# A change to a kernel

A Trainium2 kernel in Tile. Each change is traced through the code before it is run; then its result is given, and at the end why.

## The inputs

From the reference program:

~~~python
D_MODEL = 1024
BATCH = 1
SEQ = 1024
DEPTH = 1
D_MIX = D_MODEL
SB_HEAD_DIM = 64
SB_WIDTH = D_MIX // 2
SB_HEADS = SB_WIDTH // SB_HEAD_DIM
GDN_HEAD_DIM = 128
GDN_WIDTH = D_MIX - SB_WIDTH
GDN_HEADS = GDN_WIDTH // GDN_HEAD_DIM
CONV_WIDTH = 4
CHUNK = 64
BLOCK_Q = 128
EPS = 1e-6
IN_SPLITS = (SB_WIDTH, SB_WIDTH, SB_WIDTH, SB_WIDTH,
             GDN_WIDTH, GDN_WIDTH, GDN_WIDTH, GDN_WIDTH,
             GDN_HEADS, GDN_HEADS)
D_IN = sum(IN_SPLITS)
kernel_name = "hybrid_stickbreak_gated_deltanet_block"
_drawn_inputs = setup_inputs
def setup_inputs(seed: int = 0) -> dict:
    key = jax.random.key(seed)
    ks = jax.random.split(key, 10)
    f32 = jnp.float32
    x = jax.random.normal(ks[0], (BATCH, SEQ, D_MODEL), f32)
    norm1_w = 1.0 + 0.02 * jax.random.normal(ks[1], (DEPTH, D_MODEL), f32)
    w_in = jax.random.normal(ks[2], (DEPTH, D_MODEL, D_IN), f32) * D_MODEL ** -0.5
    sb_norm_w = 1.0 + 0.02 * jax.random.normal(ks[3], (DEPTH, SB_HEAD_DIM), f32)
    gdn_conv_w = jax.random.normal(ks[4], (DEPTH, CONV_WIDTH, 3 * GDN_WIDTH), f32) * CONV_WIDTH ** -0.5
    gdn_A_log = jnp.log(jax.random.uniform(ks[5], (DEPTH, GDN_HEADS), f32, 1.0, 16.0))
    dt = jnp.exp(jax.random.uniform(ks[6], (DEPTH, GDN_HEADS), f32, float(np.log(1e-3)), float(np.log(1e-1))))
    gdn_dt_bias = dt + jnp.log(-jnp.expm1(-dt))
    gdn_norm_w = 1.0 + 0.02 * jax.random.normal(ks[7], (DEPTH, GDN_HEAD_DIM), f32)
    w_out = jax.random.normal(ks[8], (DEPTH, D_MIX, D_MODEL), f32) * D_MIX ** -0.5
    final_norm_w = 1.0 + 0.02 * jax.random.normal(ks[9], (D_MODEL,), f32)
    return {"x": x, "norm1_w": norm1_w, "w_in": w_in, "sb_norm_w": sb_norm_w,
            "gdn_conv_w": gdn_conv_w, "gdn_A_log": gdn_A_log, "gdn_dt_bias": gdn_dt_bias,
            "gdn_norm_w": gdn_norm_w, "w_out": w_out, "final_norm_w": final_norm_w}
def setup_inputs(seed=0):
    import zlib
    import numpy as np
    out = dict(_drawn_inputs(seed))
    spreads = {}
    factors = {'norm1_w': 3.154, 'sb_norm_w': 6.45, 'gdn_norm_w': 7.69, 'final_norm_w': 2.846}
    for name, (base, spread) in spreads.items():
        noise = np.random.default_rng([zlib.crc32(name.encode()), seed]).standard_normal(out[name].shape)
        drawn = base * np.exp(spread * noise) if base else spread * noise
        out[name] = __import__('jax').numpy.asarray(drawn.astype(out[name].dtype))
    for name, factor in factors.items():
        out[name] = (out[name] * factor).astype(out[name].dtype)
    return out
~~~

## The kernel

This version passes the check below. Parts that the changes do not touch are left out, as marked.

~~~python
import heapq
from contextlib import ExitStack
import numpy as np
import concourse.bass as bass
import concourse.tile as tile
from concourse import mybir
from concourse.masks import make_identity
F32 = mybir.dt.float32
F32R = mybir.dt.float32r
I32 = mybir.dt.int32
AF = mybir.ActivationFunctionType
ALU = mybir.AluOpType
AX = mybir.AxisListType
P = 128
T = 1024
D = 1024
NB = T // P
NK = D // P
SBH = 8
SBD = 64
GH = 4
EPS = 1e-6
ORDER = "G0 v1 k0 G1 k1 G2 k2 G3 k3 z4 z5 z6 z7 z0 z1 z2 z3".split()
LOADS = "k0 k1 x0 k2 x1 x2 k3 x3 x4 k4 x5 k5 x6 x7 k6 k7 c0 c1 c2 c3 s c4 c5 c6 c7".split()
WINDOWS = 3
OUT_WEIGHTS, DELTA, WEIGHTS, BANK, WINDOW, OUTPUT, RESULT, DECAYS = -1, 0, 2, 5, 10, 12, 20, 25
SAME = 130
HOPS = {"A": 145, "G": 75, "P": 197, "V": 130, "S": 900}
TO_PE = 70
SLACK = 450
GAP = "gap"
PORT = 60
def _rsqrt(V, pool, y, a, n, tag):
    u = pool.tile([P, n], F32, tag=tag, name=tag) if pool else tag
    V.tensor_scalar(y.bitcast(I32), a.bitcast(I32), -0.5, float(0x5F3759DF), ALU.mult, ALU.add)
    for _ in range(3):
        V.scalar_tensor_tensor(u, y, -0.5, y, ALU.mult, ALU.mult)
        V.tensor_tensor(u, u, a, ALU.mult)
        r = V.scalar_tensor_tensor(y, u, 1.5, y, ALU.add, ALU.mult)
    return r
class Op:
    def __init__(self, eng, ins, cost, prio, seq, table):
        self.eng, self.ins, self.cost, self.prio, self.seq, self.table = eng, ins, cost, prio, seq, table
        self.waits, self.ready, self.end, self.users, self.followers, self.begun = 0, 0.0, None, [], [], False
        self.port = self.late = False
class Region:
    def __init__(self, shape, space, before):
        self.free = int(np.prod(shape[1:]))
        self.space = space
        n = 1 if space == bass.MemoryType.PSUM else 4 * self.free if space == "SB" else -(-self.free * shape[0] // 16)
        self.writer = np.full(n, -1, np.int64)
        self.mark = np.zeros(n, bool)
        self.reads, self.ops, self.before, self.prev, self.open = [], [], before, None, False
# ... lines 54 to 69 left out
    def idle(self, now):
        return not self.open and all(o.end is not None and o.end <= now for o in self.ops)
class Pool:
    def __init__(self, ck, pool, space="SB", before=()):
        self.ck, self.pool, self.space, self.before = ck, pool, space, list(before)
        self.slots, self.all, self.last = {}, [], {}
    def tile(self, shape, dtype, name, tag=None, bufs=1):
        if tag is None:
            t = self.pool.tile(shape, dtype, name=name)
        else:
            t = self.pool.tile(shape, dtype, tag=tag, bufs=bufs, name=name)
        key = tag or name
        slots = self.slots.setdefault(key, [])
        before = list(self.before)
        if len(slots) == bufs:
            old = next((r for r in slots if r.idle(self.ck.now)), None) or next(r for r in slots if not r.open)
            slots.remove(old)
            before += old.ops
        r = Region(shape, self.space, before)
        r.prev = self.last.get(key)
        self.last[key] = r
        slots.append(r)
        self.all.append(r)
        self.ck.regions[t.tensor.name] = r
        return t
    def room(self, tag, bufs):
        slots = self.slots.get(tag, ())
        return len(slots) < bufs or any(r.idle(self.ck.now) for r in slots)
    def ops(self):
        return [o for r in self.all for o in r.ops]
class Fixed:
    def __init__(self, ck, nc, places):
        self.ck, self.nc, self.count = ck, nc, 0
        self.slots, self.at = {}, {}
        for tag, (size, bufs) in places.items():
            at = -(-nc.sbuf_base // 32) * 32
            nc.alloc_sbuf_tensor(f"fixed_{tag}", [P, size * bufs // 4], F32)
            self.slots[tag] = [(at + size * n, None) for n in range(bufs)]
    def tile(self, shape, dtype, name, tag):
        slots = self.slots[tag]
        at, old = next((s for s in slots if s[1] is None or s[1].idle(self.ck.now)), slots[0])
        slots.remove((at, old))
        r = Region(shape, "SB", old.ops if old else ())
        r.prev = old
        slots.append((at, r))
        return self.place(shape, dtype, name, at, r)
    def room(self, tag):
        return any(r is None or r.idle(self.ck.now) for _, r in self.slots[tag])
    def place(self, shape, dtype, name, at, r):
        self.count += 1
        t = self.nc.alloc_sbuf_tensor_at(f"{name}f{self.count}", shape, dtype, offset=at).ap()
        self.at[t.tensor.name] = at
        self.ck.regions[t.tensor.name] = r
        return t
    def words(self, t, name):
        n = t.tensor.name
        return self.place(list(t.shape), F32R, name, self.at[n], self.ck.regions[n])
class Model:
    def __init__(self, engines):
        self.now, self.events, self.seq = 0.0, [], 0
        self.regions = {}
        self.heads = {e: [] for e in "VAGS"}
        self.busy = {e: False for e in "VAGS"}
        self.order = {e: [] for e in "VAGS"}
        self.pe, self.pe_busy, self.pe_began, self.table, self.dma = [], False, 0.0, None, 0.0
        self.prio, self.pe_rows = 0, 128
        self.held = {"V": 0.0, "G": 0.0}
        for e, real in engines.items():
            setattr(self, e, Recorder(self, e, real))
    def hold(self, *tiles):
        for t in tiles:
            self.regions[t.tensor.name].open = True
    def free(self, *tiles):
        for t in tiles:
            self.regions[t.tensor.name].open = False
    def at(self, t, f, *args):
        self.seq += 1
        heapq.heappush(self.events, (t, self.seq, f, args))
    def advance(self):
        t, _, f, args = heapq.heappop(self.events)
        self.now = max(self.now, t)
        f(*args)
# ... lines 152 to 212 left out
    def hop(self, d, op):
        return SAME if d.eng == op.eng != "S" else HOPS[d.eng] + (TO_PE if op.eng == "P" else 0)
    def begin(self, op):
        op.begun = True
        for u in op.followers:
            self.wake(u, self.now)
    def wake(self, u, t):
        u.waits -= 1
        u.ready = max(u.ready, t)
        if not u.waits:
            if u.eng != "P":
                self.at(max(self.now, u.ready), self.arrive, u)
            elif u is self.pe[0]:
                self.pull()
    def finish(self, op):
        op.end = self.now
        for u in op.users:
            self.wake(u, op.end + self.hop(op, u))
        self.at(op.end + HOPS[op.eng] + TO_PE + SLACK, lambda: None)
    def arrive(self, op):
        if op.late:
            op.late = False
            return
        heapq.heappush(self.heads[op.eng], (op.prio, op.seq, op))
        if not self.busy[op.eng]:
            self.start(op.eng)
# ... lines 239 to 259 left out
    def done(self, op):
        self.busy[op.eng] = False
        if op.eng != "S":
            self.finish(op)
        self.start(op.eng)
    def pull(self):
        if self.pe and not self.pe_busy and not self.pe[0].waits:
            op = self.pe[0]
            self.pe_busy = True
            self.begin(op)
            at = max(self.now, op.ready, self.pe_began + op.load)
            self.pe_began = at
            if op.rows != self.pe_rows:
                at += 150
                self.pe_rows = op.rows
            self.at(at + op.cost, self.pe_done)
    def pe_done(self):
        op = self.pe.pop(0)
        self.pe_busy = False
        self.finish(op)
        self.pull()
def rows(ap):
    return next(n for n in (32, 64, 128) if ap.shape[0] <= n)
class Recorder:
    def __init__(self, model, eng, real):
        self.model, self.eng, self.real = model, eng, real
# ... lines 286 to 302 left out
def shares(eng, name, outs, inputs):
    n = sum(ap.space != bass.MemoryType.PSUM and np.prod(ap.shape[1:]) > 1 for ap in inputs)
    if eng == "V" and name in ("tensor_scalar", "tensor_copy") and outs[0].space != bass.MemoryType.PSUM and outs[0].shape[-1] % 2 == 0:
        n += 1
    return eng == "G" and n > 0 or eng == "V" and n > 1
def contiguous(ap):
    n = 1
    for s, m in ap.ap[::-1][:-1] if ap.space != bass.MemoryType.DRAM else ap.ap[::-1]:
        if s != n and m > 1:
            break
        n *= m
    return 4 * n
# ... lines 315 to 345 left out
    def __init__(self, gen, prio, other):
        self.gen, self.prio, self.other = gen, prio, other
        self.waits, self.gate, self.gap = [], None, False
    def ready(self, ck):
        if self.gate and not self.gate():
            return False
        return all(o.end is not None and o.end + HOPS[o.eng] + TO_PE + SLACK <= ck.now for o in self.waits)
def interleave(ck, room, streams):
    while streams:
        now = []
        if not ck.pe:
            free = room()
            now = [s for s in streams if (free or s.prio >= 100) and s.ready(ck)]
        if not now:
            if not ck.events:
                raise RuntimeError("streams wait for each other")
            ck.advance()
            continue
        s = min(now, key=lambda q: (q.gap, q.prio))
        for q in streams:
            q.gap = False
        s.gate, s.waits = None, []
        ck.prio = s.other
        try:
            r = next(s.gen)
        except StopIteration:
            streams.remove(s)
            continue
        if callable(r):
            s.gate = r
        elif r == GAP:
            s.gap = True
        elif isinstance(r, Stream):
            streams.append(r)
        elif r is not None:
            s.waits = r if isinstance(r, list) else [r]
    while ck.events:
        ck.advance()
def block(tc, xT_d, x_d, n1_d, wE_d, wQ_d, wC_d, conv_d, alog_d, dtb_d, mixw_d, wo_d, fnw_d, out_d):
    nc = tc.nc
    ck = Model({"V": nc.vector, "A": nc.scalar, "G": nc.gpsimd, "P": nc.tensor, "S": nc.sync})
    V, A, G, TE, S = ck.V, ck.A, ck.G, ck.P, ck.S
    with ExitStack() as top:
        top.enter_context(tc.manual_schedule(engines={mybir.EngineType.PE}))
        def open_pool(name, space="SB", ctx=top, before=(), **kw):
            if space != "SB":
                kw["space"] = getattr(bass.MemoryType, space)
            return Pool(ck, ctx.enter_context(tc.tile_pool(name=name, bufs=1, **kw)), space, before)
# ... lines 394 to 397 left out
        def pst(tag, bufs):
            return ps.tile([P, 512], F32, tag=tag, bufs=bufs, name=tag)
# ... lines 400 to 403 left out
        stepr = cst.tile([P, 512], F32R, name="step")
# ... lines 405 to 407 left out
        conv = cst.tile([P, 12, 4], F32, name="conv")
        mixw = cst.tile([P, NK], F32, name="mixw")
        rstd = cst.tile([P, NB], F32, name="rstd")
        rs8 = cst.tile([P, NB], F32, name="rs8")
        ns8 = cst.tile([P, NB], F32, name="ns8")
        half = cst.tile([P, SBH], F32, name="half")
        V.memset(half, -0.5)
        root = cst.tile([P, 4], F32, name="root")
        V.memset(root, 0.5)
        def rsqrt(y, a, n):
            return G.tensor_tensor(y, a, half[:, 0:n], ALU.pow)
        eye = fx.tile([P, P], F32, "eye", "sg0")
# ... lines 420 to 422 left out
        rsg = cst.tile([P, GH, NB], F32, name="rsg")
        gsc = {n: cst.tile([P, GH, NB], F32, name=n) for n in ("beta", "cum", "eg", "neg", "egl", "kd")}
        qk_s = dr.tile([8, 2, P, T], F32R, name="qk_s")
        v_s = dr.tile([NB, P, SBH, 2, SBD], F32R, name="v_s")
        gate_s = dr.tile([NK, P, T], F32, name="gate_s")
        g_s = dr.tile([GH, 3, P, T], F32, name="g_s")
        o_s = dr.tile([NB, P, 512], F32, name="o_s")
        og_s = dr.tile([NB, P, GH, P], F32, name="og_s")
        rs_s = dr.tile([NB, P], F32, name="rs_s")
        cum_s = dr.tile([2, GH, NB, P], F32, name="cum_s")
        dt_s = dr.tile([GH, 2, P, 4, P], F32, name="dt_s")
        xd0 = dr.tile([16, 16], F32, name="xd0")
        xds = [dr.tile([32 * 1024 + 528], F32, name=f"xd{i}") for i in range(2)]
        at_ = open_pool("att", side="right")
        proj_ctx = top.enter_context(ExitStack())
        pr = open_pool("pr", side="right")
        px = open_pool("px", ctx=proj_ctx, side="right")
        xh = px.tile([P, NK, T], F32R, name="xh")
        xl = px.tile([P, NK, T], F32R, name="xl")
        s0_ctx = top.enter_context(ExitStack())
        s0 = open_pool("s0", ctx=s0_ctx)
        n1 = s0.tile([P, 24], F32, name="n1")[:, 0:NK]
        rbc = s0.tile([P, T], F32, name="rbc")
        def turned(tp, parts):
            ck.hold(tp)
            for u, a in enumerate(parts):
                if a.dtype == F32R:
                    TE.transpose(tp[:, u * P:(u + 1) * P].bitcast(F32R), a, idr)
                else:
                    TE.transpose(tp[:, u * P:(u + 1) * P], a, ident)
            ck.free(tp)
            yield from ()
        class Columns:
            def __init__(self, e):
                self.e, self.raw, self.hl = e, [], []
            def load(self):
                ck.prio, prio = WEIGHTS, ck.prio
                for u in range(2):
                    r = pr.tile([P, 512], F32, tag="wer", bufs=2, name="wer")
                    S.dma_start(r, wE_d[self.e, :, u * 512:u * 512 + 512])
                    self.raw.append(r)
                ck.prio = prio
            def split(self):
                ck.prio, prio = WEIGHTS, ck.prio
                r = self.raw[len(self.hl)]
                h = pr.tile([P, 4, P], F32R, tag="weh", bufs=3, name="weh")
                l = pr.tile([P, 4, P], F32R, tag="wel", bufs=3, name="wel")
                hf = h.rearrange("p k e -> p (k e)")
                A.activation(hf, r, AF.Copy)
                G.tensor_tensor(l.rearrange("p k e -> p (k e)"), r, hf.bitcast(F32), ALU.subtract)
                self.hl.append((h, l))
                ck.prio = prio
        def mm3(out, lh, ll, rh, rl, start, stop):
            TE.matmul(out, lh, rh, start=start, stop=False)
            TE.matmul(out, lh, rl, start=False, stop=False)
            TE.matmul(out, ll, rh, start=False, stop=stop)
        def later(op, first):
            if not first.begun:
                first.followers.append(op)
                op.late = op.late or not op.waits
                op.waits += 1
        def q_evac(pt, i, half):
            hs = slice(half * 512, (half + 1) * 512)
            j = 2 * i + half
            apart = j in (1, 3, 5)
            if apart:
                pool, tags, bufs = ((at_, ("ah", "al"), 2), (pr, ("kt", "kt"), 2))[j % 4 // 2]
                hi, lo = [pool.tile([P, 512], F32R, tag=tag, bufs=bufs, name="xq") for tag in tags]
            else:
                t = s0.tile([P, 2, 512], F32R, tag="xr", bufs=5, name="xq")
                hi, lo = t[:, 0, :], t[:, 1, :]
            A.activation(hi, pt, AF.Copy)
            V.tensor_tensor(lo, pt, hi.bitcast(F32), ALU.subtract)
            ck.prio, prio = 1, ck.prio
            if apart:
                later(S.dma_start(qk_s[i, 0, :, hs].bitcast(F32), hi.bitcast(F32)), scale)
                later(S.dma_start(qk_s[i, 1, :, hs].bitcast(F32), lo.bitcast(F32)), scale)
            else:
                later(S.dma_start(qk_s[i, :, :, hs].rearrange("a p t -> p a t").bitcast(F32), t.bitcast(F32)), scale)
            ck.prio = prio
        chl = []
        for tag, bufs in (("kh", 1), ("kl", 1), ("q2", 1), ("v2a", 1), ("sg2", 1), ("cc", 2), ("cc", 2), ("sg3", 1)):
            if tag[0] == "s":
                chl.append(fx.tile([P, 2, 520], F32R, "chl", tag))
            else:
                t = at_.tile([P, 1040 + (48 if tag == "kl" else 0)], F32R, tag=tag, bufs=bufs, name="chl")
                chl.append(t[:, 0:1040].rearrange("p (a e) -> p a e", a=2))
        sm = fx.tile([P, 768], F32, "sm", "sg1")
# ... lines 511 to 518 left out
        nc.scalar.dma_start(n1, n1_d)
        A.activation(rs8, half, AF.Copy)
        for _ in range(7):
            TE.matmul(qp[7][:, 0:P], ident, ident, start=True, stop=True)
        raw, loads = [], {}
        for k in range(NK):
            w = s0.tile([P, 512], F32, tag="wcr", bufs=6, name="wq")
            wh = s0.tile([P, 512], F32R, tag="wqh", bufs=2, name="wqh")
            wl = s0.tile([P, 512], F32R, tag="wql", bufs=2, name="wql")
            xr = fx.tile([P, T], F32, f"xr{k}", "kq") if k < 4 else s0.tile([P, T], F32, name=f"xr{k}")
            raw.append(xr)
            lows = []
            for part, u, n in (("w", 0, 1), ("x", 0, 1)) if k else (("x", 0, 2), ("w", 0, 2), ("w", 1, 2), ("x", 1, 2)):
                size = (T if part == "x" else 512) // n
                es = slice(u * size, (u + 1) * size)
                if part == "w":
# ... lines 535 to 537 left out
                    else:
                        A.activation(wh[:, es], w[:, es], AF.Copy)
                    lows.append(V.tensor_tensor(wl[:, es], w[:, es], wh[:, es].bitcast(F32), ALU.subtract))
                else:
                    dma = S.dma_start(xr[:, es], xT_d[k * P:(k + 1) * P, es])
                    A.activation(xh[:, k, es], xr[:, es], AF.Copy, scale=n1[:, k:k + 1])
                    split = [xr[:, es], n1[:, k:k + 1], xh[:, k, es].bitcast(F32), ALU.mult, ALU.subtract]
                    if k or u:
                        V.scalar_tensor_tensor(xl[:, k, es], *split)
# ... lines 547 to 559 left out
            for pair in ((0, 2), (4, 6), (1, 3), (5, 7)):
                for a, (lw, rx) in enumerate(((wh, xh), (wl, xh), (wh, xl))):
                    for j in pair:
                        TE.matmul(qp[j], lw[:, (j // 2) * P:(j // 2) * P + P], rx[:, 0, (j % 2) * 512:(j % 2) * 512 + 512], start=a == 0, stop=False)
        ck.prio = 0.2
        for b in range(NB):
            xr = s0.tile([P, T], F32, tag="xr", bufs=5, name="xr")
            loads[f"x{b}"] = [S.dma_start(xr, x_d[b * P:(b + 1) * P, :])]
            A.activation(xr, xr, AF.Square, accum_out=ssx[:, b:b + 1])
        ck.prio = -0.5
        V.tensor_scalar(ssx, ssx, 1.0 / D, EPS, ALU.mult, ALU.add)
        _rsqrt(V, None, rstd, ssx, NB, ux)
        V.tensor_copy(rcol[:, 0:NB], rstd)
# ... lines 573 to 576 left out
        ck.prio = 0.4
        for b in range(NB):
            wc = s0.tile([P, 520], F32, tag="wcr", bufs=6, name="wcr")
            loads[f"c{b}"] = [S.dma_start(wc, wC_d[:, b, :])]
            A.activation(chl[b][:, 0, :], wc, AF.Copy)
            (V if b < 2 else G).tensor_tensor(chl[b][:, 1, :], wc, chl[b][:, 0, :].bitcast(F32), ALU.subtract)
        loads["s"] = [scale]
# ... lines 584 to 586 left out
        ck.prio = 0.6
# ... lines 588 to 591 left out
        ck.prio = 0.3
        for j in range(8):
            q_evac(qp[j], j // 2, j % 2)
        ck.prio = 3
# ... lines 596 to 599 left out
        ck.prio = 0
        def first(f, *args, bank=BANK, **kw):
            ck.prio, prio = bank, ck.prio
            f(*args, **kw)
            ck.prio = prio
        def v_evac(pt, b, col, h0, scale):
            src = pt[:, col:col + 256].rearrange("p (h d) -> p h d", d=SBD)
            v2 = at_.tile([P, 4, 2, SBD], F32R, tag=("al", "ah")[b % 2], bufs=2, name="v2e")
            A.activation(v2[:, :, 0, :], src, AF.Copy, scale=scale)
            V.scalar_tensor_tensor(v2[:, :, 1, :], src, scale, v2[:, :, 0, :].bitcast(F32), ALU.mult, ALU.subtract)
            S.dma_start(v_s[b, :, h0:h0 + 4, :, :].bitcast(F32), v2.bitcast(F32))
        early = Columns(8)
        early.load()
        early.split()
        early.split()
        vp = [pp(), pp(), pz(), pc(), pz(), pz(), pz(), po()]
        for k0 in range(0, NK, 2):
# ... lines 617 to 620 left out
            for k in (k0, k0 + 1):
                A.activation(xh[:, k, :], raw[k], AF.Copy)
                V.tensor_tensor(xl[:, k, :], raw[k], xh[:, k, :].bitcast(F32), ALU.subtract)
        for b in range(NB):
# ... lines 625 to 629 left out
        ck.prio = 3
# ... lines 631 to 633 left out
        ck.prio = 0
        s0_ctx.close()
        gdn_ctx = top.enter_context(ExitStack())
        gd = open_pool("gd", ctx=gdn_ctx, before=s0.ops())
        xinv = gd.tile([P, 8, P], F32, name="xinv")
        xs = gd.tile([P, 8, 16], F32, name="xs")
        G.memset(xinv, 0.0)
        flags = {}
        gst = {}
        busy = {"w0": 0, "w1": 0, "w2": 0, "w3": 0, "T": 0, "al": 0, "po": 0}
        def values():
            for b in range(NB):
                yield lambda: ps.room("pp", 2)
                bs = slice(b * P, (b + 1) * P)
                pt = pp()
                for k in range(NK):
                    mm3(pt[:, 0:256], xh[:, k, bs], xl[:, k, bs], chl[k][:, 0, 264:520], chl[k][:, 1, 264:520], k == 0, k == NK - 1)
                    if k % 2 and k < NK - 1:
                        yield
                v_evac(pt, b, 0, 4, 1.0)
                yield
            flags["v1"] = True
        def decays(me):
            n32 = GH * NB
            V.tensor_tensor(xg, ga[:, :, 4:8].rearrange("p c h -> p h c"), dtb.unsqueeze(2).to_broadcast([P, GH, NB]), ALU.add)
            V.scalar_tensor_tensor(ab, xg, -1.0, xg, ALU.mult, ALU.max)
            A.activation(ug, ab, AF.Exp, scale=-1.0)
            A.activation(ea, alog, AF.Exp)
            V.tensor_scalar(y1, ug, 2.0, None, ALU.add)
            V.reciprocal(y1, y1)
            V.tensor_tensor(y1, y1, ug, ALU.mult)
            V.tensor_tensor(y2, y1, y1, ALU.mult)
            V.tensor_scalar(hn, y2, 1.0 / 17.0, 1.0 / 15.0, ALU.mult, ALU.add)
            for c in (13.0, 11.0, 9.0, 7.0, 5.0, 3.0, 1.0):
                V.tensor_tensor(hn, hn, y2, ALU.mult)
                V.tensor_scalar(hn, hn, 1.0 / c, None, ALU.add)
            V.tensor_tensor(hn, hn, y1, ALU.mult)
            V.tensor_scalar(xg, xg, 0.0, None, ALU.max)
            V.scalar_tensor_tensor(hn, hn, 2.0, xg, ALU.mult, ALU.add)
            r = V.scalar_tensor_tensor(hn, hn, -1.0, ea.unsqueeze(2).to_broadcast([P, GH, NB]), ALU.mult, ALU.mult)
            hf = hn.rearrange("p h c -> p (h c)")
            yield r
            gp = pz()
            TE.matmul(gp[:, 0:n32], triu, hf, start=True, stop=True)
            TE.matmul(gp[:, n32:2 * n32], ones, hf, start=True, stop=True)
            cum = gsc["cum"]
            fl = lambda t: t.rearrange("p h c -> p (h c)")
# ... lines 681 to 688 left out
            ct = pz()
            TE.transpose(ct[0:n32, 0:P], fl(cum), ident)
            TE.transpose(ct[0:n32, P:2 * P], fl(gsc["eg"]), ident)
            cs = at_.tile([P, 2 * P], F32, tag="al", bufs=2, name="cs")
            V.tensor_copy(cs[0:n32], ct[0:n32, 0:2 * P])
            S.dma_start(cum_s.rearrange("a h c j -> (h c) a j"), cs[0:n32].rearrange("p (a j) -> p a j", a=2))
            yield
            me.other = DECAYS
            for h in range(GH):
                for g in range(2):
                    hc = slice(4 * g, 4 * g + 4)
                    dt = gd.tile([P, 4, P], F32, tag=("kn", "at", "nkv")[(2 * h + g) % 3], bufs=4, name="dt")
# ... lines 701 to 709 left out
        def k_evac(i):
            def evac(pt, half):
                hs = slice(half * 512, (half + 1) * 512)
                hi = pr.tile([P, 512], F32R, tag="sqh", bufs=1, name="sqh")
                first(A.activation, hi, pt, AF.Copy)
                lo = pr.tile([P, 512], F32R, tag="kt", bufs=2, name="kt")
                first(V.tensor_tensor, lo, pt, hi.bitcast(F32), ALU.subtract)
                S.dma_start(qk_s[4 + i, 0, :, hs].bitcast(F32), hi.bitcast(F32))
                return S.dma_start(qk_s[4 + i, 1, :, hs].bitcast(F32), lo.bitcast(F32))
            return evac
        def z_evac(i):
            bank = OUT_WEIGHTS if i == 3 else BANK
            def evac(pt, half):
                hs = slice(half * 512, (half + 1) * 512)
                zs = pr.tile([P, 512], F32, tag="sqh", bufs=1, name="zs")
                first(A.activation, zs, pt, AF.Sigmoid, bank=bank)
                zt = pr.tile([P, 512], F32, tag="kt", bufs=2, name="zt")
                first(V.tensor_tensor, zt, pt, zs, ALU.mult, bank=bank)
                return S.dma_start(gate_s[i, :, hs], zt)
            return evac
        def g_evac(h, kind):
            wv = conv[:, 4 * kind + h, :]
            last = []
            def evac(pt, half):
                pre = gd.tile([P, 515], F32, tag="pre", bufs=2, name="pre")
                if half == 0:
                    V.memset(pre[:, 0:3], 0.0)
                else:
                    A.activation(pre[:, 0:3], last[0][:, 512:515], AF.Copy)
                last.append(pre)
                first(A.activation, pre[:, 3:515], pt, AF.Copy)
                ac = pr.tile([P, 512], F32, tag="kt", bufs=2, name="ac")
                first(A.activation, pt, pre[:, 0:512], AF.Copy, scale=wv[:, 0:1])
                for i in range(1, 4):
                    first(V.scalar_tensor_tensor, ac if i == 3 else pt, pre[:, i:i + 512], wv[:, i:i + 1], pt, ALU.mult, ALU.add)
                sg = pre[:, 0:512]
                A.activation(sg, ac, AF.Sigmoid)
# ... lines 747 to 749 left out
        def projections():
# ... lines 751 to 757 left out
            def take():
                for n, (name, ok) in enumerate(todo):
                    if ok():
                        del todo[n]
# ... lines 762 to 771 left out
            def split(nxt, n):
                while nxt and nxt[1] and len(nxt[1].hl) < n:
                    nxt[1].split()
# ... lines 775 to 815 left out
        def until(name):
            yield lambda: name in flags
            yield flags[name]
        def delta_pre():
            yield from decays(pre)
            for h in range(GH):
                for g in range(2):
                    u = 2 * h + g
                    yield from until(f"l{u}g")
                    yield from gdn_pre(h, g)
        def delta_load():
            yield lambda: "dec" in flags
            for h in range(GH):
                for g in range(2):
# ... lines 830 to 835 left out
                    kq = fx.tile([P, 4, 2, P], F32, "kq", "kq")
# ... lines 837 to 844 left out
                    vt = gd.tile([P, 4, P], F32R, tag="vt", name="vt")
                    flags[f"v{u}g"] = S.dma_start(vt.rearrange("p c t -> p (c t)").bitcast(F32), g_s[h, 2, :, ts])
                    gst[h, g].update(vt=vt)
        def delta_substitute():
            for h in range(GH):
                yield from gdn_sub(h)
        def delta_solve():
            for h in range(GH):
                yield from until(f"x{h}")
                yield from gdn_inv(h)
                for g in range(2):
                    flags[f"i{2 * h + g}"] = True
        def delta_scan():
            for h in range(GH):
                for g in range(2):
                    u = 2 * h + g
                    yield lambda: f"i{u}" in flags
                    yield from until(f"q{u}")
                    yield from gdn_chain(h, g)
                    flags[f"c{u}"] = gst[h, g]["done"]
            flags["g"] = True
        def gdn_pre(h, g):
# ... lines 867 to 869 left out
            kn = gd.tile([P, 4, P], F32, tag="kn", bufs=4, name="kn")
            ss = gd.tile([P, 2, 4], F32, tag="ss", name="ss")
            cb = gd.tile([P, 4, P], F32, tag="cb", name="cb")
            S.dma_start(cb, cum_s[1, h, cs].partition_broadcast(P))
            dt = gd.tile([P, 4, P], F32, tag="dt", bufs=4, name="dt")
            S.dma_start(dt, dt_s[h, g])
            nkv = gd.tile([P, 4, P], F32, tag="nkv", bufs=4, name="nkv")
# ... lines 877 to 888 left out
            r2b = gd.tile([P, 4], F32, tag="r2b", bufs=4, name="r2b")
            V.reciprocal(r2b, ss[:, 0, :])
            G.tensor_tensor(r2b, r2b, gsc["beta"][:, h, cs], ALU.mult)
            mr2b = gd.tile([P, 4], F32, tag="mr2b", name="mr2b")
            r = G.tensor_scalar(mr2b, r2b, -1.0, None, ALU.mult)
            r2k = gd.tile([P, 4], F32, tag="r2k", bufs=4, name="r2k")
            G.tensor_tensor(r2k, r2b, gsc["kd"][:, h, cs], ALU.mult)
            qn = gd.tile([P, 2, 4], F32, tag="qe", bufs=4, name="qn")
# ... lines 897 to 901 left out
            at = gd.tile([P, 4, P], F32, tag="at", bufs=4, name="at")
# ... lines 903 to 926 left out
        def identities():
            S.dma_start(xs.rearrange("p r i -> p (r i)"),
                        xd0.rearrange("(g r) i -> g (r i)", g=2).unsqueeze(0).to_broadcast([64, 2, 128]))
        def gdn_sub(h):
# ... lines 931 to 933 left out
            bd = dr.tile([32, 32, 32], F32, tag="bd", bufs=2, name="bd")
# ... lines 935 to 942 left out
            br = gd.tile([P, 16, 32], F32, tag="bs", name="br")
# ... lines 944 to 946 left out
            for k in range(15):
                n = 15 - k
                tm = gd.tile([P, 8, 16], F32, tag="tm", name="tm")
# ... lines 950 to 955 left out
            xe = dr.tile([64, P], F32, tag="xe", bufs=2, name="xe")
# ... lines 957 to 961 left out
        def gdn_inv(h):
# ... lines 963 to 967 left out
            nb = gd.tile([P, 16, 32], F32, tag="br", name="nb")
            S.dma_start(nb.rearrange("p k i -> p (k i)")[:, 0:496], bdf[:, 16:512].unsqueeze(1).to_broadcast([32, 4, 496]))
            xa = gd.tile([P, 4, 32], F32, tag="xc", name="xa")
            S.dma_start(xa.rearrange("p r i -> p (r i)"), rows)
            xb = gd.tile([P, 16, 16], F32, tag="xb", name="xb")
            yield S.dma_start(xb.rearrange("p k i -> p (k i)"), xe.rearrange("(n u) f -> n (u f)", u=2).unsqueeze(1).to_broadcast([32, 4, 256]))
            def times(dst, left, right):
                for v in range(2):
                    t = gd.tile([P, 2, 16, 16], F32, tag="tt", bufs=2, name="tt")
                    G.tensor_tensor(t, left[:, 2 * v:2 * v + 2, 0:16].unsqueeze(2).to_broadcast([P, 2, 16, 16]),
                                    right[:, :, 0:16].rearrange("p k j -> p j k").unsqueeze(1).to_broadcast([P, 2, 16, 16]), ALU.mult)
                    r = V.tensor_reduce(dst[:, 2 * v:2 * v + 2, :], t, AX.X, ALU.add)
                return r
            yx = gd.tile([P, 4, 16], F32, tag="yt", name="yx")
# ... lines 982 to 984 left out
            xc = gd.tile([P, 8, 32], F32, tag="xc", name="xc")
            yield S.dma_start(xc, xd[0:32768].rearrange("(g c b r i) -> (b r) (g c) i", g=2, c=4, b=4, r=32, i=32))
            wc = gd.tile([P, 8, 32], F32, tag="wc", name="wc")
            r = V.transpose(wc.rearrange("p c i -> p (c i)"), xc.rearrange("p c i -> p (c i)"))
            wy = gd.tile([P, 8, 64], F32, tag="br", name="wy")
            W = wy[0:64]
# ... lines 991 to 1002 left out
            y1 = gd.tile([P, 8, 32], F32, tag="yt", name="y1")
# ... lines 1004 to 1035 left out
        def gdn_chain(h, g):
# ... lines 1037 to 1039 left out
            X = xinv[:, 4 * g:4 * g + 4, :]
            sso = gd.tile([P, 4], F32, tag="sso", name="sso")
            s_prev = gst[h, 0].get("state")
            pend = []
            for j in range(4):
# ... lines 1045 to 1049 left out
                else:
                    TE.matmul(ks, kq[:, j, 0, :], s_prev, start=True, stop=True)
                    xc = gd.tile([P, P], F32, tag="xct", bufs=2, name="xct")
                    yield V.scalar_tensor_tensor(xc, ks, gsc["neg"][:, h, c:c + 1], nkv[:, j, :], ALU.mult, ALU.add)
                TE.matmul(tx, X[:, j, :], xc, start=True, stop=True)
                vr = gd.tile([P, P], F32, tag="vr", bufs=2, name="vr")
                r = None
                if c < NB - 1:
                    v2 = gd.tile([P, P], F32, tag="v2", bufs=2, name="v2")
# ... lines 1059 to 1061 left out
                if c < NB - 1:
                    ds = pz()[:, 0:P]
                    TE.matmul(ds, kn[:, j, :], v2, start=True, stop=True)
                    s_new = gd.tile([P, P], F32, tag="state", bufs=3, name="state")
# ... lines 1066 to 1072 left out
                def out(c=c, j=j, s_in=s_prev, vr=vr):
                    ob = pz()[:, 0:P]
                    if c > 0:
                        TE.matmul(ob, kq[:, j, 1, :], s_in, start=True, stop=False)
                    TE.matmul(ob, at[:, j, :], vr, start=(c == 0), stop=True)
                    oe = gd.tile([P, P], F32, tag="goe", bufs=2, name="goe")
                    A.activation(oe, ob, AF.Copy)
                    S.dma_start(og_s[c, :, h, :], oe)
                    A.activation(ob, ob, AF.Square, accum_out=sso[:, j:j + 1])
                    return t_s
# ... lines 1083 to 1093 left out
        def attention():
            yield lambda: "v1" in flags and "dec" in flags
            for i in range(2):
                ccs.append(at_.tile([P, T + 1], F32, tag="cc", bufs=2, name="cc"))
                V.memset(ccs[i][:, T:T + 1], 0.0)
            for h in range(SBH):
                yield lambda: f"k{h // 2}" in flags
                kh = at_.tile([P, 1040], F32R, tag="kh", name="kh")[:, 16:1040]
                kl = at_.tile([P, T], F32R, tag="kl", name="kl")
                q2 = at_.tile([P, T], F32R, tag="q2", name="q2")
                i, r = h // 2, slice((h % 2) * 64, (h % 2) * 64 + 64)
                loads = []
                twice = lambda a: a[r, :].unsqueeze(1).to_broadcast([SBD, 2, T])
                for t, src in ((q2, qk_s[i, :, r, :].rearrange("n d t -> d n t")), (kh, twice(qk_s[4 + i, 0])), (kl, twice(qk_s[4 + i, 1]))):
                    loads.append(S.dma_start(t.bitcast(F32), src.bitcast(F32)))
# ... lines 1109 to 1117 left out
        def attention_values():
            yield lambda: "v1" in flags and "dec" in flags
            for h in range(SBH):
                yield lambda: h == 0 or f"e{h - 1}3" in flags
                hd["v", h] = v2 = at_.tile([P, NB, P], F32R, tag="v2a", name="v2a")
                flags[f"va{h}"] = S.dma_start(v2.bitcast(F32), v_s[:, :, h].rearrange("b s u d -> s b (u d)").bitcast(F32))
        def window(h, w, tok):
            q2, kh, kl = hd[h]
            sg2 = fx.tile([P, 2, 256 * (w + 1)], F32, "sg", f"sg{w}")
            prods = []
            for i in range(2):
# ... lines 1129 to 1132 left out
                cuts = (0, 384, end) if end == 640 else (*range(0, end, 512), end)
                for s0, s1 in list(zip(cuts, cuts[1:]))[::-1]:
                    n = s1 - s0
                    z = pz()
                    TE.matmul(z[:, 0:n], q2[:, b * P:(b + 1) * P], kh[:, s0:s1], start=True, stop=False)
                    TE.matmul(z[:, 0:n], q2[:, b * P:(b + 1) * P], kl[:, s0:s1], start=False, stop=True)
                    A.activation(sg[:, s0:s1], z[:, 0:n], AF.Sigmoid, scale=rs8[:, b:b + 1])
                    A.activation(z[:, 0:n], z[:, 0:n], AF.Sigmoid, scale=ns8[:, b:b + 1])
                    own = step[:, 512 - n:512][:, ::-1] if s1 == end else step[:, 0:1].to_broadcast([P, n])
                    V.tensor_tensor_scan(cc[:, s0:s1][:, ::-1], z[:, 0:n][:, ::-1], own,
                                         0.0 if s1 == end else cc[:, s1:s1 + 1], ALU.mult, ALU.max)
                    if s0:
                        yield
                prods.append(G.tensor_tensor(sg[:, 0:end], sg[:, 0:end], cc[:, 1:end + 1], ALU.mult))
# ... lines 1147 to 1151 left out
            st = fx.words(sg2, "st")
            parts = []
            for j in range(w + 2):
                if j <= w:
                    yield lambda: busy["al"] < 2
                    busy["al"] += 1
                    blocks = [(s, i) for s in (2 * j, 2 * j + 1) for i in range(2) if s <= 2 * w + i]
                    n = len(blocks)
                    tp = pz()
                    yield from turned(tp, [st[:, i, s * P:(s + 1) * P] for s, i in blocks])
                    ah = at_.tile([P, 512], F32R, tag="ah", bufs=2, name="ah")
                    al = at_.tile([P, 512], F32R, tag="al", bufs=2, name="al")
                    A.activation(ah[:, 0:n * P], tp[:, 0:n * P], AF.Copy)
                    r = V.tensor_tensor(al[:, 0:n * P], tp[:, 0:n * P], ah[:, 0:n * P].bitcast(F32), ALU.subtract)
                    if j == w:
                        busy["T"] = 0
                        busy[tok] = 0
                    parts.append((ah, al, r))
                    yield
                if j == 0:
                    continue
                if j == 1:
                    yield lambda: busy["po"] == 0
                    busy["po"] = 1
                    ov = po()
                    yield from until(f"va{h}")
                    v2 = hd["v", h]
                ah, al, r = parts[j - 1]
                yield r
                for s in (2 * (j - 1), 2 * (j - 1) + 1):
                    i0 = 0 if s <= 2 * w else 1
                    c = slice(256 * (s % 2), 256 * (s % 2) + (1 if i0 else 2) * P)
                    for m, t in enumerate((ah, al)):
                        TE.matmul(ov[:, i0 * P:256], v2[:, s, :], t[:, c], start=(s == 0 and m == 0), stop=(s == 2 * w + 1 and m == 1))
                busy["al"] -= 1
                if j < w + 1:
                    yield
            o2 = fx.tile([P, 256], F32, "o2", "o2")
            yield A.activation(o2, ov[:, 0:256], AF.Copy)
            busy["po"] = 0
            op = pz()
            ot = fx.words(o2, "ot")
            for i in range(2):
                TE.transpose(op[:, i * P:(i + 1) * P].bitcast(F32R), ot[:, i * P:(i + 1) * P], idr)
            oe = at_.tile([P, 2, SBD], F32, tag="oe", bufs=2, name="oe")
            V.tensor_reduce(oe, op[:, 0:256].rearrange("p (i u d) -> p i d u", i=2, u=2), AX.X, ALU.add)
            flags[f"e{h}{w}"] = S.dma_start(o_s[2 * w:2 * w + 2, :, h * SBD:(h + 1) * SBD].rearrange("b t d -> t b d"), oe)
            yield
        wts = {}
        pools = {}
        def weights_of(pool, ks, tag, bufs):
            ks = list(ks)
            raws = {}
            def load(k):
                r = pool.tile([P, D], F32, tag=tag, bufs=bufs, name="wor")
                raws[k] = r, S.dma_start(r, wo_d[k * P:(k + 1) * P, :])
            for k in ks[:2]:
                load(k)
            for n, k in enumerate(ks):
                w, landed = raws[k]
                yield landed
                wh, wl = [pool.tile([P, D], F32R, name=f"wo{c}{k}") for c in "hl"]
                A.activation(wh, w, AF.Copy, scale=mixw[:, k:k + 1])
                wts[k] = wh, wl, V.scalar_tensor_tensor(wl, w, mixw[:, k:k + 1], wh.bitcast(F32), ALU.mult, ALU.subtract)
                if n + 2 < len(ks):
                    load(ks[n + 2])
        def out_weights():
            yield lambda: "g" in flags
            gdn_ctx.close()
            pools[0] = open_pool("f0", before=gd.ops())
            flags["pool0"] = True
            yield from weights_of(pools[0], range(4, 8), "xr", 3)
        def out_weights_attention():
            yield lambda: "proj" in flags and "pool0" in flags
            proj_ctx.close()
            pools[1] = open_pool("f1", before=px.ops(), side="right")
            flags["pool1"] = True
            yield from weights_of(pools[1], range(4), "wr", 2)
            fnw = wts["fnw"] = pools[1].tile([P, D], F32, name="fnw")
            S.dma_start(fnw, fnw_d.partition_broadcast(P))
        def block_inputs():
            mg = fx.tile([P, 2, 512], F32, "mg", "kq")
            return mg, mg[:, 0, :], mg[:, 1, :].rearrange("p (k t) -> p k t", k=4)
        def split(pool, mg, gt):
            tp = pz()
            mw = fx.words(mg, "mw")
            yield from turned(tp, [mw[:, 0, j * P:(j + 1) * P] for j in range(4)])
            fv = pools[0].tile([P, 512], F32, tag="mf", name="mf")
            V.tensor_tensor(fv, tp, gt.rearrange("p k t -> p (k t)"), ALU.mult)
            ck.free(mg)
            mh, ml = [pool.tile([P, 4, P], F32R, tag=f"m{c}", bufs=3, name=f"m{c}") for c in "hl"]
            A.activation(mh.rearrange("p k t -> p (k t)"), fv, AF.Copy)
            r = G.tensor_tensor(ml.rearrange("p k t -> p (k t)"), fv, mh.rearrange("p k t -> p (k t)").bitcast(F32), ALU.subtract)
            ck.hold(mh, ml)
            return mh, ml, r
        ready = {}
        def block_tile(b, name):
            return pools[0].tile([P, D], F32, tag="xr", bufs=3, name=name) if b < 3 else pools[1].tile([P, D], F32, tag="yr", bufs=5, name=name)
        def enter_delta():
            yield lambda: "pool0" in flags and "z7" in flags and len(wts) > 1
            f0 = pools[0]
            for b in range(NB):
# ... lines 1254 to 1256 left out
                S.dma_start(gt, gate_s[4:8, :, b * P:(b + 1) * P].rearrange("k e t -> e k t"))
                ck.hold(mg)
                for g in range(GH):
                    gs = slice(g * P, (g + 1) * P)
# ... lines 1261 to 1264 left out
        def enter_x():
            yield lambda: ("in", 0, 1) in ready
            for b in range(NB):
                yield lambda: b < 3 or "pool1" in flags
                xs_[b] = block_tile(b, "xr")
                S.dma_start(xs_[b], x_d[b * P:(b + 1) * P, :])
                ck.hold(xs_[b])
                yield
        def prepare(g):
            for b in range(NB):
                yield lambda: ("in", b, g) in ready and (b < 3 or f"{'ad'[g]}{b - 3}" in flags) and (b > 2 or g or f"d{5 + b}" in flags)
                mg, gt, r = ready["in", b, g]
                yield r
                yield lambda: ps.room("pz", 4)
                ready[b, g] = yield from split(pools[0], mg, gt)
                yield
        def product(b, g, parts):
            yield lambda: (b, g) in ready
            mh, ml, r = ready[b, g]
# ... lines 1284 to 1298 left out
        def products_delta():
            for b in range(NB):
                for got in product(b, 1, (slice(0, 512), slice(512, D))):
                    if not isinstance(got, tuple):
                        yield got
                        continue
                    n, hs, yp, xr = got
                    r = V.tensor_tensor(xr[:, hs], yp, xr[:, hs], ALU.add)
                    if n == 1:
                        flags[f"d{b}"] = r
                        ck.free(*ready[b, 1][:2])
                    yield
        def enter_attention():
            yield lambda: "pool1" in flags and "z3" in flags and 3 in wts
            f0, f1 = pools[0], pools[1]
            for b in range(NB):
# ... lines 1315 to 1320 left out
                sq = f0.tile([P, 512], F32, tag="sq", name="sq")
                A.activation(sq, mx, AF.Square)
                ss = f0.tile([P, SBH], F32, tag="ssb", name="ssb")
                V.tensor_reduce(ss, sq.rearrange("p (h d) -> p h d", d=SBD), AX.X, ALU.add)
                rs = f0.tile([P, SBH], F32, tag="rsb", name="rsb")
# ... lines 1326 to 1329 left out
        def products_attention():
            yield lambda: f"d{NB - 1}" in flags
            for b in range(NB):
# ... lines 1333 to 1335 left out
                for got in product(b, 0, parts):
# ... lines 1337 to 1340 left out
                    if sy is None:
                        sy = pools[0].tile([P, 3], F32, tag="sy", bufs=2, name="sy")
                        yf = block_tile(0, "yf") if last else y
                    V.tensor_tensor(y[:, hs], yp, y[:, hs], ALU.add)
                    junk = pools[1].tile([P, 584], F32, tag="yj", name="yj")
# ... lines 1346 to 1358 left out
                    ry = pools[0].tile([P, 1], F32, tag="ry", bufs=2, name="ry")
# ... lines 1360 to 1385 left out
        for ops in ck.order.values():
            for a, b in zip(ops, ops[1:]):
                tc.add_manual_dep(b.ins, a.ins.name, order, reason="order")
def kernel(x, norm1_w, w_in, sb_norm_w, gdn_conv_w, gdn_A_log, gdn_dt_bias, gdn_norm_w, w_out, final_norm_w):
    import numpy as np
    import concourse.bacc as bacc
    from concourse.bass_utils import run_bass_kernel_spmd
    arrays = layout(x, norm1_w, w_in, sb_norm_w, gdn_conv_w, gdn_A_log, gdn_dt_bias, gdn_norm_w, w_out, final_norm_w)
    nc = bacc.Bacc("TRN2", target_bir_lowering=False, num_devices=1, dynamic_dma_scratch_size=1024)
    args = [nc.dram_tensor(n, a.shape, mybir.dt.from_np(a.dtype), kind="ExternalInput").ap() for n, a in arrays.items()]
    args.append(nc.dram_tensor("out", (T, D), F32, kind="ExternalOutput").ap())
    with tile.TileContext(nc, schedule_with_timeline_sim=True) as tc:
        block(tc, *args)
    r = run_bass_kernel_spmd(nc, [arrays], core_ids=[0])
    return r.results[0]["out"].reshape(1, T, D)
# ... lines 1401 to 1416 left out
~~~

## The check

Each version is built for the chip and then run in the instruction-level simulator with its race detector on. The run must end, and the outputs must be finite and agree with the reference within bounds. A version can fail by a data race, a semaphore race, a deadlock, NaN or inf, wrong values, a read of memory that it has not written, or a refusal by the build. The simulator fills memory that was never written with NaN and refuses most reads of bytes that still belong to an earlier tile. Tile gives a tile its slot at its first write; tiles of one tag take their slots in the order in which the code first writes them, while other ready work may be reordered; a deadlock over slots is found when the kernel is built. The race detector takes semaphore waits and drains, with what follows from them, as order. Queue order serves between TensorE's matmuls and transposes, except in the row-tile case below; on another engine it does not order a compute instruction's write after an earlier compute instruction's read, whatever the distance. It also counts as data races, when nothing orders them, two engines on one PSUM bank and 32-partition quadrant, reads included; two matmuls from different row tiles of one tiling mode into one bank and quadrant; and two Pool instructions in which different Q7 cores both read or both write the same 16 partitions, the cores being counted from each operand's start partition. A wait on an engine's compute instruction covers its earlier compute instructions. Most reads of SBUF or PSUM bytes last written under another tensor's name are refused, padding included.

## Change 1, to the kernel above

~~~diff
--- before.py
+++ after.py
@@ -484,12 +484,11 @@
         def q_evac(pt, i, half):
             hs = slice(half * 512, (half + 1) * 512)
             j = 2 * i + half
-            apart = j in (1, 3, 5)
+            apart = j == 3
             if apart:
-                pool, tags, bufs = ((at_, ("ah", "al"), 2), (pr, ("kt", "kt"), 2))[j % 4 // 2]
-                hi, lo = [pool.tile([P, 512], F32R, tag=tag, bufs=bufs, name="xq") for tag in tags]
+                hi, lo = [pr.tile([P, 512], F32R, tag="kt", bufs=2, name="xq") for _ in range(2)]
             else:
-                t = s0.tile([P, 2, 512], F32R, tag="xr", bufs=5, name="xq")
+                t = at_.tile([P, 2, 512], F32R, tag="ahl", bufs=2, name="xq") if j in (1, 5) else s0.tile([P, 2, 512], F32R, tag="xr", bufs=5, name="xq")
                 hi, lo = t[:, 0, :], t[:, 1, :]
             A.activation(hi, pt, AF.Copy)
             V.tensor_tensor(lo, pt, hi.bitcast(F32), ALU.subtract)
@@ -602,12 +601,18 @@
             ck.prio, prio = bank, ck.prio
             f(*args, **kw)
             ck.prio = prio
+        v2p = [None]
         def v_evac(pt, b, col, h0, scale):
             src = pt[:, col:col + 256].rearrange("p (h d) -> p h d", d=SBD)
-            v2 = at_.tile([P, 4, 2, SBD], F32R, tag=("al", "ah")[b % 2], bufs=2, name="v2e")
+            if b % 2 == 0:
+                v2p[0] = at_.tile([P, 2, 4, 2, SBD], F32R, tag="ahl", bufs=2, name="v2e")
+                ck.hold(v2p[0])
+            v2 = v2p[0][:, b % 2]
             A.activation(v2[:, :, 0, :], src, AF.Copy, scale=scale)
             V.scalar_tensor_tensor(v2[:, :, 1, :], src, scale, v2[:, :, 0, :].bitcast(F32), ALU.mult, ALU.subtract)
             S.dma_start(v_s[b, :, h0:h0 + 4, :, :].bitcast(F32), v2.bitcast(F32))
+            if b % 2:
+                ck.free(v2p[0])
         early = Columns(8)
         early.load()
         early.split()
@@ -689,7 +694,7 @@
             ct = pz()
             TE.transpose(ct[0:n32, 0:P], fl(cum), ident)
             TE.transpose(ct[0:n32, P:2 * P], fl(gsc["eg"]), ident)
-            cs = at_.tile([P, 2 * P], F32, tag="al", bufs=2, name="cs")
+            cs = at_.tile([P, 8 * P], F32, tag="ahl", bufs=2, name="cs")[:, 0:2 * P]
             V.tensor_copy(cs[0:n32], ct[0:n32, 0:2 * P])
             S.dma_start(cum_s.rearrange("a h c j -> (h c) a j"), cs[0:n32].rearrange("p (a j) -> p a j", a=2))
             yield
@@ -1159,14 +1164,14 @@
                     n = len(blocks)
                     tp = pz()
                     yield from turned(tp, [st[:, i, s * P:(s + 1) * P] for s, i in blocks])
-                    ah = at_.tile([P, 512], F32R, tag="ah", bufs=2, name="ah")
-                    al = at_.tile([P, 512], F32R, tag="al", bufs=2, name="al")
+                    ahl = at_.tile([P, 2, 512], F32R, tag="ahl", bufs=2, name="ahl")
+                    ah, al = ahl[:, 0, :], ahl[:, 1, :]
                     A.activation(ah[:, 0:n * P], tp[:, 0:n * P], AF.Copy)
                     r = V.tensor_tensor(al[:, 0:n * P], tp[:, 0:n * P], ah[:, 0:n * P].bitcast(F32), ALU.subtract)
                     if j == w:
                         busy["T"] = 0
                         busy[tok] = 0
-                    parts.append((ah, al, r))
+                    parts.append((ahl, r))
                     yield
                 if j == 0:
                     continue
@@ -1176,18 +1181,19 @@
                     ov = po()
                     yield from until(f"va{h}")
                     v2 = hd["v", h]
-                ah, al, r = parts[j - 1]
+                ahl, r = parts[j - 1]
+                ov2 = ov.rearrange("p (m t) -> p m t", m=2)
                 yield r
                 for s in (2 * (j - 1), 2 * (j - 1) + 1):
                     i0 = 0 if s <= 2 * w else 1
                     c = slice(256 * (s % 2), 256 * (s % 2) + (1 if i0 else 2) * P)
-                    for m, t in enumerate((ah, al)):
-                        TE.matmul(ov[:, i0 * P:256], v2[:, s, :], t[:, c], start=(s == 0 and m == 0), stop=(s == 2 * w + 1 and m == 1))
+                    TE.matmul(ov2[:, :, i0 * P:256], v2[:, s, :], ahl[:, :, c], start=s == 0, stop=s == 2 * w + 1)
                 busy["al"] -= 1
                 if j < w + 1:
                     yield
             o2 = fx.tile([P, 256], F32, "o2", "o2")
-            yield A.activation(o2, ov[:, 0:256], AF.Copy)
+            A.activation(o2, ov[:, 0:256], AF.Copy)
+            yield V.tensor_tensor(o2, ov[:, 256:512], o2, ALU.add)
             busy["po"] = 0
             op = pz()
             ot = fx.words(o2, "ot")
~~~

### Trace

1. The diff, hunk by hunk.
 - `q_evac`: `apart` is now only j=3 (two `kt` tiles). j=1 and j=5 take one `[P,2,512]` tile of the new tag `ahl` (bufs 2) and the single-DMA path.
 - `v_evac`: a pair tile `[P,2,4,2,64]` of `ahl`, allocated and held at even b, freed at odd b.
 - `decays`: `cs` becomes a `[P,1024]` tile of `ahl`, sliced to 256 columns.
 - `window`: `ah`/`al` become halves of one `ahl` tile, and `parts` holds two items.
 - `window` product: one matmul into `ov2` `[P,2,n]` replaces two. `o2` is then formed by an ACT copy and a VectorE add.

2. Space. Before, `ah` and `al` took 2 × 2048 bytes each, 8192 bytes per partition. Now `ahl` takes 2 × 4096 = 8192. Every `ahl` tile shown has 1024 words: 2·512, 2·4·2·64 and 8·128. No growth is seen.

3. `q_evac`, j by j. Before, j=1 and 5 gave `j % 4 // 2` = 0 (`at_`) and j=3 gave 1 (`pr`). Now j=3 takes `kt` twice with bufs 2, as before. j=1 (i=0, half 1) and j=5 (i=2, half 1) take the two `ahl` slots. `hi, lo = t[:, 0, :], t[:, 1, :]` are written by ACT and VectorE, 512 columns each. The DMA then sends all of `t` to `qk_s[i, :, :, hs].rearrange("a p t -> p a t")`. SBUF partitions stay in dim 0 and all 1024 words are written. Plane 0 gets hi and plane 1 gets lo, the same layout as from the two separate DMAs. `t` is bound in exactly the branch that uses it.

4. `v_evac`, first trips. b=0: a tile is allocated and held, and half 0 is written and stored to `v_s[0]`. b=1: half 1 of the same tile is written and stored to `v_s[1]`, then freed. b=2: a new tile. The slice `[:, b % 2]` is `[P,4,2,64]`, the shape of the old tile, so the writes and the DMA index as before. The second pass, in `values`, again runs b=0..7 with h0=4; every hold at 0, 2, 4, 6 is freed at 1, 3, 5, 7.

5. Can the held tile starve an allocation? `slots` has two entries and at most one is open, because `v2p` holds one pair at a time. `next(r for r in slots if not r.open)` therefore always finds one. `cs` can land between b even and b odd of `values`, since both are streams. The tiles are then: pair k−1 (complete), pair k (half written, held), `cs`. `cs` takes the slot of pair k−1, whose accesses are all issued. The odd half of pair k needs no new slot. The next pair needs pair k or `cs` to end, and neither waits on the next pair. No cycle closes.

6. Is the first pair blocked by `q_evac` tiles? The third `ahl` tile (b=0 of the early pass) waits for j=1's store. That store is held by `later(..., scale)` until `scale` has begun; `scale` is created in left-out lines, earlier than `v_evac`. The old `al` tile of b=0 waited for the slot of j=1's low part, stored with the same `later`. The wait is of the same kind and its direction is still older to newer.

7. `cs`. The writer is `V.tensor_copy(cs[0:n32], ...)`, 32 partitions × 256 columns; the DMA reads exactly `cs[0:n32]` as `(a j)` with a=2. The unwritten 768 columns are read by nobody. No NaN reaches `cum_s`.

8. `ahl` in `window`, slot count. `busy["al"] < 2` is tested before each tile and released after its products are issued, so at most two are outstanding. Windows start after `"v1"` and `"dec"`. `flags["v1"]` is set after b=7, so no held pair remains. Whether `dec` is set after the `cs` store is not printed, but `cs` has its write and its DMA issued together, so its slot comes free by itself. With windows X and Y holding A and B, and B's products issued first, a third tile is admitted only then and B's slot comes free. No deadlock.

9. Written columns against read columns. w=0, j=0: blocks (0,0), (0,1), (1,1), so n=3 and 384 columns of each half are written. s=0: i0=0, c=0:256. s=1: 1 > 0, so i0=1, c=256:384. All lie inside 384. For w=2, j=1: n=4 and 512 columns are written; s=2, 3 have i0=0 and c=0:256 and 256:512. Last j of w=3: s=6 reads 0:256, s=7 reads 256:384 of n=3. Applied to both halves by `ahl[:, :, c]`, nothing unwritten is read.

10. The matmul's shapes. Moving `[128, 2, 256]` is 512 columns, output `ov2[:, :, 0:256]` 512 fp32 = 2048 bytes: one bank, at the limit of 512 that the Trainium skill sets. With i0=1 both are `[128,2,128]`, a strided output with steps along the partition only. `po()` is defined in left-out lines; `pst` makes `[P, 512]` tiles, and `ov.rearrange` with m=2 then gives 256 per half. Stationary `v2[:, s, :]` is `[128,128]` F32R, and both halves of `ahl` were written as F32R.

11. Accumulation. Question: does the second half start clean without its own start? At s=0, i0=0 for every w, so the `start` matmul covers all 512 columns and overwrites them. The skill's zero region is the whole bank, and it is cleared only at s=0. Later products add on set bits. At s=2w+1 only columns 128:256 and 384:512 are touched; the final s holds no contribution for i=0, by causality. No second start wipes the low half.

12. Values. Columns 0:256 hold v2ᵀ·ah, 256:512 hold v2ᵀ·al. `V.tensor_tensor(o2, ov[:, 256:512], o2, ALU.add)` gives their sum, what one accumulation gave up to fp32 rounding. Column order (i, t) agrees: 0:128 is i=0, 128:256 is i=1. The later transpose and reduction over u are unchanged.

13. The added VectorE instruction. One input is in PSUM and one in SBUF, within the skill's limit of one PSUM input. The output is SBUF, in place over `o2` at equal addresses, elementwise, with no 2-port mode for `tensor_tensor`. Bank question: ACT reads columns 0:256 and VectorE 256:512 of one bank, which collide if concurrent. VectorE reads `o2`, which that ACT instruction writes, so it waits for ACT's completion, which is after ACT's reads. Ordered.

14. After the add. `yield V.tensor_tensor(...)` makes the stream wait on the last writer of `o2`, and only then `busy["po"] = 0` and the transposes of `ot` follow. `ot` shares the Region of `o2` through `words`, so the later writer is recorded for the same bytes. The next `po` tile waits for both readers of the old one. How `record` turns this into dependencies is left out. No race appears from the printed lines.

15. Weighing. No fault was found. The riskiest new access is the VectorE read of `ov[:, 256:512]` beside ACT's read of the same bank; its `o2` operand orders it. Next is the three-dimensional matmul output, covered whole by the start at s=0. What stays unseen is the left-out cost and recording code meeting a three-dimensional matmul operand. The forecast is a pass.

Verdict before the run: it passes the check (chance of passing: 86 in 100).

### Result

The version passed the check. It also gave the right result on a Trainium2 chip.

## Why change 1 passed

A near version was refused by the build:

~~~text
AssertionError: tensor_tensor: in0 and in1 cannot both be in PSUM; an instruction reads at most one non-scalar input from PSUM (copy one to SBUF first)
  line 1385, in block: interleave(ck, lambda: ps.room("pz", 4),
  line 370, in interleave: r = next(s.gen)
  line 1195, in window: yield V.tensor_tensor(o2, ov[:, 0:256], ov[:, 256:512], ALU.add)
  line 289, in call: ins = f(*args, **kw).ins
~~~

From that version to this one:

~~~diff
--- before.py
+++ after.py
@@ -1193,5 +1193,6 @@
                     yield
             o2 = fx.tile([P, 256], F32, "o2", "o2")
-            yield V.tensor_tensor(o2, ov[:, 0:256], ov[:, 256:512], ALU.add)
+            A.activation(o2, ov[:, 0:256], AF.Copy)
+            yield V.tensor_tensor(o2, ov[:, 256:512], o2, ALU.add)
             busy["po"] = 0
             op = pz()
~~~

The riskiest point is merging the two halves of the product. One matmul now leaves the high part's product in columns 0:256 of `ov` and the low part's in 256:512, so their sum needs two PSUM regions. The near version added them directly: `V.tensor_tensor(o2, ov[:, 0:256], ov[:, 256:512], ALU.add)`. The build refused it: "in0 and in1 cannot both be in PSUM". That message states the deciding rule. The Trainium skill's page "PSUM — Partial Sum Buffer" agrees, adding that the chip would read the second PSUM input as zeros without an error (not run for this kernel).

This version first runs `A.activation(o2, ov[:, 0:256], AF.Copy)`, then `V.tensor_tensor(o2, ov[:, 256:512], o2, ALU.add)`: one PSUM input and one SBUF input.

The two lines read one PSUM bank from two engines, which would be a collision if concurrent. VectorE reads the `o2` that ACT writes, so it waits for ACT to complete.

The accumulation also holds: at s=0, `i0` is 0 for every w, so the `start` matmul covers all 512 columns, and later matmuls add to either half without a second start.

The trace in hindsight. The forecast was right. Step 13 decided it: one PSUM input, and the `o2` dependence between ACT and VectorE. Step 11 closed the shared-bank accumulation.



Step 4 rested on left-out lines for the first pass of `v_evac`, step 6 for where `scale` is made, and step 10 for `po()`. Step 8 did not test two windows each holding one `ahl` tile while needing a second. The printed `busy["T"] = 0` at `j == w` suggests that one window transposes at a time, but the line that takes `busy["T"]` is left out.

The pass settles the doubts in steps 14 and 15 for this build: recording and cost code accept the three-dimensional matmul operands, and no race was reported.

To carry over. When two accumulations are merged into two halves of one PSUM bank and summed afterwards, check that the sum takes only one PSUM tensor input, that the two engines' reads of the bank are ordered (here the data dependence through `o2` does it), and that no second start wipes the other half.
